# A change to a kernel

A Trainium2 kernel in Tile for eight cores. Each change is traced through the code before it is run; then its result is given, and at the end why.

## The inputs

From the reference program:

~~~python
D_MODEL = 1024
BATCH = 1
SEQ = 128
DEPTH = 2
DEC_BATCH = 1
DEC_SEQ = 512
PAST_LEN = 128
GRID_W = 64
N_HEADS = 8
HEAD_DIM = 64
W_ATT = N_HEADS * HEAD_DIM
NA_ROWS = 8
NA_COLS = 16
NA_SPAN = 2 * NA_COLS
ROPE_BASE = 10000.0
Q_BLOCK = 128
W_CONV = 512
CONV_K = 31
W_POOL = 512
POOL_WINDOWS = (2, 4, 8, 16)
POOL_GROUP = W_POOL // len(POOL_WINDOWS)
W_SGU = 512
SGU_GROUPS = 4
SGU_GROUP_W = W_SGU // SGU_GROUPS
SGU_CHUNK = 128
N_BRANCH = 4
BRANCH_W = 512
N_EXPERTS = 16
EC_CAPACITY = 2
D_EXPERT = 1024
EPS = 1e-6
NEG_INF = -1e30
IN_SIZES = (W_ATT, W_ATT, W_ATT, 2 * W_CONV, W_POOL, W_SGU, W_SGU, N_BRANCH * D_MODEL)
D_IN = sum(IN_SIZES)
IN_SPLITS = tuple(int(s) for s in np.cumsum(IN_SIZES)[:-1])
kernel_name = "hybrid_diffusion_parallel_mixer_step"
~~~

The reference program's inputs, by name, type and shape, before any split over the cores:

~~~text
x_prompt: bfloat16 [1, 128, 1024]
x_sample: bfloat16 [1, 512, 1024]
cache_k: bfloat16 [1, 2, 8, 128, 64]
cache_v: bfloat16 [1, 2, 8, 128, 64]
c: bfloat16 [1, 1024]
c_ctx: bfloat16 [1024]
w_ada: bfloat16 [2, 1024, 6144]
b_ada: bfloat16 [2, 6144]
norm1_g: bfloat16 [2, 1024]
w_in: bfloat16 [2, 1024, 8192]
rpb: bfloat16 [2, 8, 15, 31]
conv_w: bfloat16 [2, 31, 512]
conv_b: bfloat16 [2, 512]
conv_ln_g: bfloat16 [2, 512]
conv_ln_b: bfloat16 [2, 512]
pool_w: bfloat16 [2, 4, 128, 128]
pool_scale: bfloat16 [2, 512]
sgu_ln_g: bfloat16 [2, 512]
sgu_ln_b: bfloat16 [2, 512]
sgu_w: bfloat16 [2, 4, 128, 128]
sgu_b: bfloat16 [2, 4, 128]
w_branch: bfloat16 [2, 4, 512, 1024]
w_out: bfloat16 [2, 1024, 1024]
norm2_g: bfloat16 [2, 1024]
w_router: bfloat16 [2, 1024, 16]
w1: bfloat16 [2, 16, 1024, 1024]
w3: bfloat16 [2, 16, 1024, 1024]
w2: bfloat16 [2, 16, 1024, 1024]
final_g: bfloat16 [1024]
~~~

## The kernel

This version passes the check below. Parts that the changes do not touch are left out, as marked.

~~~python
from contextlib import ExitStack
import numpy as np
import ml_dtypes
from concourse import mybir, bass
BF = mybir.dt.bfloat16
HF = mybir.dt.float16
F32 = mybir.dt.float32
I32 = mybir.dt.int32
ACT = mybir.ActivationFunctionType
ALU = mybir.AluOpType
AX = mybir.AxisListType
RG = [list(range(8))]
SYNC = mybir.DependencyInfo(mybir.DependencyClass.Sync, mybir.DependencyReason.DATA)
ALL = ("core_a", "core_b", "hbm")
T = 640
L = 512
EPS = 1e-6
def input_shard_spec():
    return {
        "w1": (None, ALL, None, None), "w3": (None, ALL, None, None), "w2": (None, ALL, None, None),
        "w_ada": (None, None, ALL), "b_ada": (None, ALL),
        "cache_k": (None, None, ALL, None, None), "cache_v": (None, None, ALL, None, None),
        "rpb": (None, ALL, None, None),
        "conv_w": (None, None, ALL), "conv_b": (None, ALL), "conv_ln_g": (None, ALL), "conv_ln_b": (None, ALL),
        "pool_w": (None, ("core_a", "core_b"), None, "hbm"), "pool_scale": (None, ALL),
        "sgu_ln_g": (None, ALL), "sgu_ln_b": (None, ALL),
        "sgu_w": (None, ("core_a", "core_b"), None, None), "sgu_b": (None, ("core_a", "core_b"), None),
        "w_branch": (None, None, None, ALL), "w_out": (None, None, ALL),
    }
C_I, C_TRI, C_ONE, C_I2, C_PERM, C_BO, C_IOTA, C_VAL, C_NEG, C_OHR = 0, 128, 256, 384, 448, 512, 514, 578, 706, 834
C_OHP = 834 + 1024
C_BF = C_OHP + 256
H_I, H_COS, H_SIN = 0, 128, 640
C_HF = 640 + 512
D_I, D_M64, D_M16 = 0, 128, 129
D_THR, D_ROW = 130, 140
D_F32 = 140 + 256
def _tables():
# ... lines 39 to 81 left out
    pc = np.zeros((8, 128, 40), np.float32)
# ... lines 83 to 87 left out
    for g, w in enumerate((2, 4, 8, 16)):
        def full(n):
            tt = np.arange(n)
            lo = np.clip(tt - w // 2, 0, n - 1)
            hi = np.clip(tt + w - w // 2 - 1, 0, n - 1)
            cnt = hi - lo + 1
            B = ((tt[:, None] >= lo[None]) & (tt[:, None] <= hi[None])) / cnt[None].astype(np.float32)
            return B - np.eye(n)
        B = full(512)
# ... lines 97 to 104 left out
def kernel(tc, ins, outs):
    nc = tc.nc
    pid = nc.partition_id()
    V, S, P, PE, SY = nc.vector, nc.scalar, nc.gpsimd, nc.tensor, nc.sync
    with ExitStack() as es:
        E_ = mybir.EngineType
# ... lines 111 to 114 left out
        pq = es.enter_context(tc.psum_pool(name="pq", bufs=4))
# ... lines 116 to 118 left out
        def big():
            cnt[0] += 1
            return pb.tile([128, 1024], F32, name=f"b{cnt[0]}", tag="b")
        def small(shape=(128, 512), dt=F32):
            cnt[0] += 1
            return pq.tile(list(shape), dt, name=f"s{cnt[0]}", tag="s")
        def at(tag, shape, dt):
            cnt[0] += 1
            return ap.tile(list(shape), dt, name=f"{tag}_{cnt[0]}", tag=tag)
        def wt(tag, shape, dt):
            cnt[0] += 1
            return wk.tile(list(shape), dt, name=f"{tag}_{cnt[0]}", tag=tag)
        def ct(name, shape, dt):
            return cp.tile(list(shape), dt, name=name)
        tbn, tfn, pcn, bandn, thn = _tables()
        THd = nc.inline_tensor(thn, name="THd")
        TH_ = ct("THT", [128, C_HF], HF)
# ... lines 136 to 139 left out
        TB = ct("TB", [128, C_BF], BF)
        TF = ct("TF", [128, D_F32], F32)
        PC = ct("PC", [128, 40], F32)
        BD = ct("BD", [128, 768], HF)
        CC = ct("CC", [128, 2, 8], BF)
        WAs = []
        def load_ada(l):
            WA = wp.tile([128, 8, 768], BF, name=f"WA{l}", tag="w")
            SY.dma_start(out=WA[:], in_=ins["w_ada"][l].rearrange("(p k) n -> p k n", k=8))
            WAs.append(WA)
        SY.dma_start(out=CC[:, 0, :], in_=ins["c"][0, :].rearrange("(p k) -> p k", k=8))
        S.dma_start(out=CC[:, 1, :], in_=ins["c_ctx"][:].rearrange("(p k) -> p k", k=8))
        load_ada(0)
        S.dma_start(out=TB[:, 0:C_VAL], in_=TBd[:, 0:C_VAL])
        PK = ct("PK", [32, 128], BF)
        V.memset(PK[:], 0.0)
        S.dma_start(out=PK[0:12, :], in_=ins["b_ada"][:, :].rearrange("l (i p) -> (l i) p", p=128))
        S.dma_start(out=PK[12:20, :], in_=ins["norm1_g"][0].rearrange("(i p) -> i p", p=128))
        S.dma_start(out=TH_[:, 0:128], in_=THd[:, 0:128])
        X0 = wp.tile([128, 5, 1024], BF, name="X0", tag="w")
        for t in (4, 0, 1, 2, 3):
            (SY if t in (0, 2) else S).dma_start(out=X0[:, t, :], in_=ins["x_prompt"][0] if t == 4 else ins["x_sample"][0, t * 128:(t + 1) * 128, :])
        IB = TB[:, C_I:C_I + 128]
        IH = TH_[:, H_I:H_I + 128]
        ONE = TB[:, C_ONE:C_ONE + 128]
        IF = TF[:, D_I:D_I + 128]
        VEC = ct("VEC", [128, 44], F32)
# ... lines 167 to 171 left out
        def load_vec():
            P.dma_start(out=PK3[0:2, :], in_=ins["norm1_g"][:, bass.ds(pid * 128, 128)])
            P.dma_start(out=PK3[2:4, :], in_=ins["norm2_g"][:, bass.ds(pid * 128, 128)])
            P.dma_start(out=PK3[4:5, :], in_=ins["final_g"][bass.ds(pid * 128, 128)].unsqueeze(0))
            for i, nm in enumerate(("conv_b", "conv_ln_g", "conv_ln_b", "pool_scale")):
                P.dma_start(out=PK2[2 * i:2 * i + 2, :].rearrange("l (h c) -> l h c", h=2), in_=ins[nm][:, :].unsqueeze(1).to_broadcast([2, 2, 64]))
            P.dma_start(out=TF[:], in_=TFd[:, :])
            P.dma_start(out=PC[:], in_=PCd[bass.ds(pid, 1), :, :].rearrange("o p f -> (o p) f"))
        def prep_vec():
            ptr = small((128, 1024), BF)
            PE.transpose(ptr[:, 0:5], PK3[:, :], IB[0:5, 0:5])
            PE.transpose(ptr[:, 12:20], PK2[:, :], IB[0:8, 0:8])
            V.tensor_copy(VEC[:, 20:25], ptr[:, 0:5])
            V.tensor_copy(VEC[:, 32:40], ptr[:, 12:20])
            V.tensor_scalar(out=VEC[:, 40:44], in0=ptr[:, 14:18], scalar1=0.5, scalar2=None, op0=ALU.mult)
        ONEK = ct("ONEK", [128, 1], BF)
        V.memset(ONEK[:], 1.0 / 1024)
        NHALF = ct("NHALF", [128, 8], F32)
        V.memset(NHALF[:], -0.5)
        def powm(dst, x, eps):
            p_, n_ = x.shape
            V.tensor_scalar(out=x, in0=x, scalar1=eps, scalar2=None, op0=ALU.add)
            P.tensor_tensor(out=dst, in0=x, in1=NHALF[0:p_, 0:n_], op=ALU.pow)
        def warm(n):
            w = small()
            for i in range(n):
                PE.matmul(w[:], IB, TB[:, 0:512], start=True, stop=True)
        XG = ct("XG", [128, 8, 650], HF)
        OB = ct("OB", [128, 8, 2, 640], HF)
        MG = ct("MG", [128, 8, 640], HF)
        MD = [ct(f"MD{l}", [128, 8, 12], F32) for l in range(2)]
        SCG = ct("SCG", [112, 8, 12], F32)
        SVG = ct("SVG", [128, 8, 10], F32)
        KVG = ct("KVG", [128, 8, 128], BF)
        LGG = ct("LGG", [128, 8, 85], F32)
        SLG = ct("SLG", [128, 8, 10], F32)
        YL = ct("YL", [128, 8, 128], HF)
        YP = ct("YP", [32, 8, 128], HF)
        XT = ct("XT", [128, 640], F32)
# ... lines 211 to 213 left out
        semi = [0]
        def bc(dst, src, rep=None, rea=None, acq=None):
            s = cc.sems[semi[0]]
            semi[0] += 1
            if rep:
                inc = cc.remote_dma_broadcast_einops(dst, src, remote_sem=s, repeat=rep)
            else:
                inc = cc.remote_dma_broadcast_einops(dst, src, remote_sem=s, rearrange=rea)
            cc.wait_inc(s, inc, acquire=[dst])
        AG = "R p f -> S p R f"
        CF = ct("CF", [128, 2, 8], F32)
        V.tensor_copy(CF[:], CC[:])
        CT_ = ct("CT_", [128, 2, 8], F32)
        S.activation(CT_[:], CF[:], ACT.Tanh, scale=0.5)
        V.scalar_tensor_tensor(out=CT_[:], in0=CT_[:], scalar=1.0, in1=CF[:], op0=ALU.add, op1=ALU.mult)
        CS = ct("CS", [128, 8, 4], BF)
        V.tensor_scalar(out=CS[:, :, 0:2], in0=CT_[:].rearrange("p s k -> p k s"), scalar1=0.5, scalar2=None, op0=ALU.mult)
        V.scalar_tensor_tensor(out=CS[:, :, 2:4], in0=CT_[:].rearrange("p s k -> p k s"), scalar=0.5, in1=CS[:, :, 0:2], op0=ALU.mult, op1=ALU.subtract)
        SELF = [ct(f"SELF{l}", [128, 6, 2], F32) for l in range(2)]
        GS = [ct(f"GS{l}", [128, 2, 2], F32) for l in range(2)]
        def mods(l):
            mods_send(l, mods_mm(l))
        def mods_mm(l):
            pm = small()
            for i in range(6):
                for k in range(8):
                    PE.matmul(pm[:, 4 * i:4 * i + 4], WAs[l][:, k, 128 * i:128 * i + 128], CS[:, k, :], start=k == 0, stop=k == 7)
            return pm
        def mods_send(l, pm):
            ms = ct(f"ms{l}", [128, 6, 2], F32)
            pv = pm[:, 0:24].rearrange("p (i s) -> p i s", s=4)
            V.tensor_tensor(out=ms[:], in0=pv[:, :, 0:2], in1=VEC[:, 6 * l:6 * l + 6].unsqueeze(2).to_broadcast([128, 6, 2]), op=ALU.add)
            last = V.tensor_tensor(out=ms[:], in0=pv[:, :, 2:4], in1=ms[:], op=ALU.add)
            bc(MD[l][:], ms[:].rearrange("p i s -> p (i s)"), rep=AG)
            return last
        def mods_self(l):
            mv = MD[l][:].rearrange("p r f -> p (r f)").rearrange("p (j b s) -> p j s b", b=8, s=2)
            tmp = at("AS", [128, 6, 2, 8], F32)
            for s in range(2):
                V.tensor_tensor(out=tmp[:, :, s, :], in0=mv[:, :, s, :], in1=PC[:, 0:8].unsqueeze(1).to_broadcast([128, 6, 8]), op=ALU.mult)
            V.tensor_reduce(out=SELF[l][:], in_=tmp[:], axis=AX.X, op=ALU.add)
            for nn, (jj, col) in enumerate(((1, 20 + l), (4, 22 + l))):
                V.tensor_scalar(out=GS[l][:, nn, :], in0=SELF[l][:, jj, :], scalar1=1.0, scalar2=VEC[:, col:col + 1], op0=ALU.add, op1=ALU.mult)
            V.tensor_scalar(out=SELF[l][:, 2, :], in0=SELF[l][:, 2, :], scalar1=0.5, scalar2=None, op0=ALU.mult)
        def mcol(l, j, k, s):
            i = (j * 8 + k) * 2 + s
            return MD[l][:].rearrange("p r f -> p (r f)")[:, i:i + 1]
        hist = []
        def paced(dma, depth=2, after=None):
            if len(hist) >= depth:
                tc.add_manual_dep(dma.ins, hist[-depth].ins.name, SYNC, reason="pace")
            if after is not None:
                tc.add_manual_dep(dma.ins, after.ins.name, SYNC, reason="window")
            hist.append(dma)
            return dma
        EW = {}
        def load_expert(nm, l, e, after=None):
            t = wp.tile([128, 8, 1024], BF, name=f"{nm}_{l}_{e}", tag="w")
            for q in range(4):
                paced(SY.dma_start(out=t[:, 2 * q:2 * q + 2], in_=ins[nm][l, e, 256 * q:256 * q + 256].rearrange("(k p) f -> p k f", p=128)), after=after)
            EW[nm, l, e] = t
        WINT = ct("WINT", [128, 8, 1152], BF)
        WBT = ct("WBT", [128, 2, 8, 128], BF)
        WOT = ct("WOT", [128, 8, 128], BF)
        W = WINT
        WSEG = ((384, 1536), (320, 1536), (64, 2048), (128, 3072), (0, 0), (192, 512), (256, 1024), (448, 3584))
        def load_win(l, which, after=None, pace=True):
            wv = ins["w_in"][l].rearrange("(k p) c -> p k c", p=128)
            def f(d):
                if pace:
                    paced(d, after=after)
                elif after is not None:
                    tc.add_manual_dep(d.ins, after.ins.name, SYNC, reason="window")
# ... lines 287 to 294 left out
        def load_wbo(l, after=None):
            for hf, sl, n in ((0, 0, 1), (1, 0, 2), (0, 1, 0), (1, 1, 3)):
                paced(SY.dma_start(out=WBT[hf * 64:hf * 64 + 64, sl, :, :], in_=ins["w_branch"][l, n].rearrange("(r c) d -> c r d", c=64)), after=after)
            paced(SY.dma_start(out=WOT[:], in_=ins["w_out"][l].rearrange("(k p) d -> p k d", p=128)), after=after)
        SM = {}
        def load_small(l, part):
            d = SM.setdefault(l, {})
            def ld(nm, shape, src, dt=BF):
                t = ct(f"{nm}{l}", shape, dt)
                SY.dma_start(out=t[:], in_=src)
                d[nm] = t
            if part == 0:
                t = ct(f"cw{l}", [31, 2, 64], BF)
                SY.dma_start(out=t[:], in_=ins["conv_w"][l].unsqueeze(1).to_broadcast([31, 2, 64]))
                d["cw"] = t
                ld("ck", [128, 64], ins["cache_k"][0, l, 0])
                ld("sgw", [128, 128], ins["sgu_w"][l, 0])
                ld("wr", [128, 8, 16], ins["w_router"][l].rearrange("(k p) e -> p k e", p=128))
                ld("wro", [128, 16], ins["w_router"][l, bass.ds(pid * 128, 128), :])
                return
            t = ct(f"lr{l}", [128, 265], BF)
            base = scr[l, 0:1]
            SY.dma_start(out=t[:], in_=bass.AP(tensor=base.tensor, offset=base.offset, ap=[[31, 8], [1, 16], [1, 265]]))
            d["lr"] = t
            ld("pw", [128, 64], ins["pool_w"][l, 0])
            ld("cv", [128, 64], ins["cache_v"][0, l, 0])
            ld("sgb", [1, 128], ins["sgu_b"][l, 0:1, :])
            t = ct(f"rows{l}", [128, 2, 64], BF)
            SY.dma_start(out=t[:, 0, :], in_=ins["sgu_ln_g"][l].partition_broadcast(128))
            SY.dma_start(out=t[:, 1, :], in_=ins["sgu_ln_b"][l].partition_broadcast(128))
            d["rows"] = t
        def prep_pe(l):
# ... lines 327 to 329 left out
            PE.transpose(pt[0:64, 0:128], d["ck"][:], IB)
            PE.transpose(pt[:, 128:256], d["sgw"][:], IB)
            tp = ct(f"tp{l}", [128, 34], BF)
            V.memset(tp[:], 0.0)
# ... lines 334 to 344 left out
        BIAS = ct("bias", [128, 4, 8, 32], BF)
        def build17(l):
            tp = SM[l]["tp"]
            for s in range(2):
                P.tensor_tensor(out=W17[:, :, s * 64:s * 64 + 64], in0=tp[:, (1 - s):(1 - s) + 33:2].unsqueeze(2).to_broadcast([128, 17, 64]),
                                in1=TB[:, C_I2:C_I2 + 64].unsqueeze(1).to_broadcast([128, 17, 64]), op=ALU.mult)
        def build_bias(l, V=V):
            lr = SM[l]["lr"]
            for n, off in enumerate((0, -8, -8, -16)):
                lv = lr[:, off + 16:off + 16 + 248]
                lv = bass.AP(tensor=lv.tensor, offset=lv.offset, ap=[lv.ap[0], [31, 8], [1, 32]])
                V.tensor_tensor(out=BIAS[:, n], in0=lv, in1=TB[:, C_VAL + 32 * n:C_VAL + 32 * n + 32].unsqueeze(1).to_broadcast([128, 8, 32]), op=ALU.mult)
                V.tensor_tensor(out=BIAS[:, n], in0=BIAS[:, n], in1=TB[:, C_NEG + 32 * n:C_NEG + 32 * n + 32].unsqueeze(1).to_broadcast([128, 8, 32]), op=ALU.add)
        scr = nc.dram_tensor("rpbpad", [2, 512], BF, kind="Internal")
        ZR = at("XR", [2, 512], BF)
# ... lines 360 to 372 left out
        XN0 = wp.tile([128, 5, 1024], HF, name="XN0", tag="w")
        r0 = ct("r0", [128, 5], F32)
        V.tensor_scalar(out=ss0[:], in0=ss0[:], scalar1=1.0 / 1024, scalar2=None, op0=ALU.mult)
        powm(r0[:], ss0[:], EPS)
        load_win(0, 5, after=ms_i, pace=False)
        SY.dma_start(out=ZR[:, 16:481], in_=ins["rpb"][:, 0].rearrange("l a b -> l (a b)"))
        load_small(0, 0)
        SY.dma_start(out=TH_[0:64, 128:C_HF], in_=THd[0:64, 128:C_HF])
        SY.dma_start(out=BD[:], in_=BDd[bass.ds(pid // 2, 1), :, :].rearrange("o p f -> (o p) f"))
        SY.dma_start(out=TB[:, C_VAL:C_OHR], in_=TBd[:, C_VAL:C_OHR])
        SY.dma_start(out=scr[:, :], in_=ZR[:])
        XO = at("UQ", [128, 5, 128], BF)
        SY.dma_start(out=XO[:, 0:4, :], in_=ins["x_sample"][0, :, bass.ds(pid * 128, 128)].rearrange("(t p) d -> p t d", p=128))
        SY.dma_start(out=XO[:, 4, :], in_=ins["x_prompt"][0, :, bass.ds(pid * 128, 128)])
        load_small(0, 1)
        load_win(0, 1)
        SY.dma_start(out=TB[0:16, C_OHR:C_BF], in_=TBd[0:16, C_OHR:C_BF])
        load_ada(1)
        load_wbo(0)
# ... lines 392 to 400 left out
        for s in range(2):
            V.scalar_tensor_tensor(out=GS0[:, :, s], in0=m1[:, :, s], scalar=1.0, in1=VEC[:, 12:20], op0=ALU.add, op1=ALU.mult)
        pa0 = big()
        def first_proj(k):
            PE.matmul(pa0[:, 0:512], W[:, k, 320:448], XG[:, k, 0:512], start=k == 0, stop=k == 7)
            PE.matmul(pa0[:, 512:640], W[:, k, 320:448], XG[:, k, 512:640], start=k == 0, stop=k == 7)
        for k in range(8):
            pt = small((128, 1024), HF)
# ... lines 409 to 412 left out
            if k % 2 == 0:
                V.tensor_scalar(out=XG[:, k, 0:512], in0=pt[:, 0:512], scalar1=GS0[:, k, 0:1], scalar2=mcol(0, 0, k, 0), op0=ALU.mult, op1=ALU.add)
                V.tensor_scalar(out=XG[:, k, 512:640], in0=pt[:, 512:640], scalar1=GS0[:, k, 1:2], scalar2=mcol(0, 0, k, 1), op0=ALU.mult, op1=ALU.add)
            else:
                S.activation(XG[:, k, 0:512], pt[:, 0:512], ACT.Identity, scale=GS0[:, k, 0:1], bias=mcol(0, 0, k, 0))
                S.activation(XG[:, k, 512:640], pt[:, 512:640], ACT.Identity, scale=GS0[:, k, 1:2], bias=mcol(0, 0, k, 1))
        for k in (5, 6, 7):
            first_proj(k)
        def startup_prep():
            prep_pe(0)
            prep_vec()
            build17(0)
            build_bias(0, P)
        load_expert("w1", 0, 0)
        def ssq_cols(out, x, eng=S):
            sq = at("tz", [128, 640], BF)
            S.activation(sq[:], x, ACT.Square)
            for t in range(5):
                PE.matmul(out[:, t:t + 1], sq[:, 128 * t:128 * t + 128], ONEK[:], start=True, stop=True)
        def hilo(dst, ps):
            d = dst[:, 640:650].bitcast(BF)
            V.tensor_copy(d[:, 0:5], ps[:, 0:5])
            V.tensor_tensor(out=d[:, 5:10], in0=ps[:, 0:5], in1=d[:, 0:5], op=ALU.subtract)
        def sumss(dst):
            t10 = wt("t10", [128, 10], F32)
            V.tensor_reduce(out=t10[:], in_=XG[:, :, 640:650].bitcast(BF).rearrange("p r t -> p t r"), axis=AX.X, op=ALU.add)
            return V.tensor_tensor(out=dst[:], in0=t10[:, 0:5], in1=t10[:, 5:10], op=ALU.add)
        def colbcast(dst, col, rows=128):
            PE.transpose(dst, col.to_broadcast([rows, 128]), IF[0:rows, 0:rows])
        def rstd(src, tag, dt=F32):
            o = at(tag, [128, 5], dt)
            powm(o[:], src[:], EPS)
            return o
        KG = 0.7978845608028654
        SPAN = (0, 8, 24, 32)
        SEG = ((0, 512), (512, 640))
        CT = {"a": (320, 0), "gu": (64, 1), "qg": (0, 2), "kv": (192, 3), "g0": (640, 4), "g1": (768, 5), "g2": (896, 6), "g3": (1024, 7)}
        E1 = {}
        def e1_pe():
            SH = at("SH", [128, 8, 2], HF)
            V.tensor_copy(SH[:], MD[1][:].rearrange("p r f -> p (r f)")[:, 0:16].rearrange("p (b s) -> p b s", s=2))
            pcc = small()
            for (w0, j) in list(CT.values())[:4]:
                for k in range(8):
                    PE.matmul(pcc[:, 2 * j:2 * j + 2], W[:, k, w0:w0 + 128], SH[:, k, :], start=k == 0, stop=k == 7)
            pcr = small()
            for s in range(2):
                for k in range(8):
                    PE.matmul(pcr[:, 64 * s:64 * s + 64], SH[:, k, s:s + 1].to_broadcast([128, 128]), W[:, k, 448:512], start=k == 0, stop=k == 7)
            E1["ps"] = (SH, pcc, pcr)
        def e1_evac():
            SH, pcc, pcr = E1["ps"]
            CCOL = at("CCOL", [128, 8, 2], F32)
            CHALF = at("CHALF", [128, 8, 2], F32)
            V.tensor_copy(CCOL[:, 0:4].rearrange("p j s -> p (j s)"), pcc[:, 0:8])
            V.tensor_scalar(out=CHALF[:, 0:4], in0=CCOL[:, 0:4], scalar1=0.5, scalar2=None, op0=ALU.mult)
            CROW = at("CROW", [128, 2, 64], F32)
            V.tensor_copy(CROW[:].rearrange("p s c -> p (s c)"), pcr[:, 0:128])
            E1["v"] = (SH, CCOL, CHALF, CROW)
        PIECE = ((0, 256), (256, 512), (512, 640))
        TL = {}
# ... lines 474 to 507 left out
        for l in range(2):
            D = SM[l]
            CCOL = CHALF = CROW = rr = None
            if l == 1:
# ... lines 512 to 516 left out
                SH, CCOL, CHALF, CROW = E1["v"]
# ... lines 518 to 528 left out
            def bcast_r():
                pr = small((128, 1024), HF)
                for t in range(5):
                    PE.transpose(pr[:, 128 * t:128 * t + 128], rh[:, t:t + 1].to_broadcast([128, 128]), IH)
                S.copy(R1[:], pr[:, 0:640])
            def proj(name):
                w0, j = CT[name]
                p = big()
                for k in range(8):
                    PE.matmul(p[:, 0:512], W[:, k, w0:w0 + 128], XG[:, k, 0:512], start=k == 0, stop=k == 7)
                    PE.matmul(p[:, 512:640], W[:, k, w0:w0 + 128], XG[:, k, 512:640], start=k == 0, stop=k == 7)
                return p
            def scaled(p):
                if l == 0:
                    return p
                t = wt("pt", [128, 640], HF)
                V.tensor_tensor(out=t[:], in0=p[:, 0:640], in1=R1[:], op=ALU.mult)
                return t
            def segs(step=1, off=0):
                if l == 0:
                    return ((0, slice(off, 640, step), slice(0, 640 // step)),)
                return tuple((s, slice(a + off, b, step), slice(a // step, b // step)) for s, (a, b) in enumerate(SEG))
            def tanh_half(out, src, j, p0=0, p1=128, step=1, off=0):
                for s, i_, o_ in segs(step, off):
                    kw = {} if l == 0 else dict(bias=CHALF[p0:p1, j, s:s + 1])
                    S.activation(out[p0:p1, o_], src[p0:p1, i_], ACT.Tanh, scale=0.5, **kw)
# ... lines 555 to 570 left out
            Y = at("Y", [128, 352], HF)
            P.memset(Y[:], 0.0)
            AS = at("AS", [128, 320], HF)
            UQB = at("UT", [128, 640], HF)
            UT, QB = UQB, UQB[0:64, :]
            TH = at("TH", [128, 320], HF)
            GT = at("GT", [128, 4, 640], HF)
# ... lines 578 to 583 left out
            ZS = MG[:, 0, :].rearrange("p (t c) -> p t c", c=128)
            VS = MG[:, 1, :].bitcast(F32).rearrange("p (t c) -> p t c", c=64)
            VQ = MG[:, 2, :].bitcast(F32).rearrange("p (t c) -> p t c", c=64)
            def tok(t):
                pz = small()
                for k in range(8):
                    PE.matmul(pz[:, 0:192], XG[:, k, 128 * t:128 * t + 128], W[:, k, 448:640], start=k == 0, stop=k == 7)
                if l == 0:
                    V.tensor_copy(VS[:, t, :], pz[:, 0:64])
                    S.copy(ZS[:, t, :], pz[:, 64:192])
                else:
                    V.scalar_tensor_tensor(out=VS[:, t, :], in0=pz[:, 0:64], scalar=rr[:, t:t + 1], in1=CROW[:, t // 4, :], op0=ALU.mult, op1=ALU.add)
                    S.activation(ZS[:, t, :], pz[:, 64:192], ACT.Copy, scale=rr[:, t:t + 1])
            for t in range(3):
                tok(t)
            t_ = scaled(p)
            for hf in range(2):
                addc(S, AS, t_, 0, 64 * hf, 64 * hf + 64, 2, hf)
            t_ = scaled(pgu)
            tanh_half(TH, t_, 1, 0, 64, 2, 0)
            addc(V, UT, t_, 1, 64, 128)
            for t in range(3, 5):
                tok(t)
            S.activation(VQ, VS, ACT.Square)
            t_ = scaled(proj("qg"))
            tanh_half(TH, t_, 2, 64, 128, 2, 1)
            addc(S if l == 0 else V, UQB, t_, 2, 0, 64, mul=0.125)
            V.scalar_tensor_tensor(out=Y[:, 8:264], in0=TH[:, 0:256], scalar=1.0, in1=AS[:, 0:256], op0=ALU.add, op1=ALU.mult)
# ... lines 612 to 614 left out
            UQ = at("XR", [128, 640], F32)
            u = UT[64:128, :]
            uq = UQ[64:128, :]
            KB = MG[:, 4, :]
            pkv = proj("kv")
            KR = MG[0:64, 5, 0:512]
            QR = MG[0:64, 6, 0:512].rearrange("p (n r c) -> p n r c", r=8, c=16)
            QP = MG[0:64, 7, 0:512].rearrange("p (n r c) -> p n r c", r=8, c=16)
            VK = MG[:, 5:7, 0:512].rearrange("p a (b c) -> p a b c", c=256)
            def unperm(tl):
                return tl.rearrange("p n r c -> p r n c")[:, ::-1, :, ::-1]
            shq = "p (r n c) -> p r n c"
            S.copy(unperm(QP), QB[:, 0:512].rearrange(shq, r=8, n=4))
            t_ = scaled(pkv)
            if l == 1:
                addc(V, KB, t_, 3)
            V.scalar_tensor_tensor(out=VS, in0=VQ, scalar=1.0, in1=VS, op0=ALU.add, op1=ALU.mult)
            SV = at("SV", [128, 10], F32)
# ... lines 633 to 637 left out
            V.tensor_reduce(out=SV[:, 5:10], in_=VQ, axis=AX.X, op=ALU.add)
            V.tensor_scalar(out=SV[:], in0=SV[:], scalar1=1.0 / 512, scalar2=None, op0=ALU.mult)
            bc(SVG[:], SV[:], rep=AG)
            vv = KB[64:128, 0:512].rearrange("p (r c) -> p r c", c=64)
            for n in range(4):
                P.tensor_copy(VK[64:128, n // 2, n % 2].rearrange("p (r c) -> p r c", c=32), vv[:, :, SPAN[n]:SPAN[n] + 32])
            pc = small()
            pk, pqq = small(), small()
            for m in range(17):
                if m == 9:
                    PE.matmul(pqq[0:64, :], TB[0:64, C_PERM:C_PERM + 64], QB[:, 0:512], start=True, stop=True)
                    PE.matmul(pk[0:64, :], TB[0:64, C_PERM:C_PERM + 64], KB[0:64, 0:512], start=True, stop=True)
                PE.matmul(pc[:, 0:336], W17[:, m, :], Y[:, m:m + 336], start=m == 0, stop=m == 16)
            YC = at("YC", [128, 2, 336], HF)
            cb = VEC[:, 32 + l:33 + l]
            S.activation(YC[:, 0, :], pc[:, 0:336], ACT.Identity, bias=cb)
            S.activation(YC[:, 1, :].bitcast(BF), pc[:, 0:336], ACT.Square, bias=cb)
            COS, SIN = TH_[0:64, H_COS:H_COS + 512], TH_[0:64, H_SIN:H_SIN + 512]
            def rotary(src, ps_, dst):
                ta = at("acc", [64, 512], HF)
                tb_ = at("cn", [64, 512], HF)
                V.tensor_tensor(out=ta[:], in0=src, in1=COS, op=ALU.mult)
                V.tensor_tensor(out=tb_[:], in0=ps_[0:64, :], in1=SIN, op=ALU.mult)
                if dst is None:
                    V.tensor_tensor(out=KR, in0=ta[:], in1=tb_[:], op=ALU.add)
                else:
                    V.tensor_tensor(out=unperm(QR), in0=ta[:].rearrange(shq, r=8, n=4), in1=tb_[:].rearrange(shq, r=8, n=4), op=ALU.add)
            rotary(QB[:, 0:512], pqq, QR)
            rotary(KB[0:64, 0:512], pk, None)
            pd = big()
            for j in range(4):
                parts = [(j, 2 if j == 0 else (4 if j == 3 else 3))]
                if j > 0:
                    parts.append((j - 1, 0))
                if j < 3:
                    parts.append((j + 1, 1))
                for n_, (i, bsel) in enumerate(parts):
                    PE.matmul(pd[:, 128 * j:128 * j + 128], ZS[:, i, :], BD[:, 128 * bsel:128 * bsel + 128], start=n_ == 0, stop=n_ == len(parts) - 1)
            PE.matmul(pd[:, 512:640], ZS[:, 4, :], BD[:, 640:768], start=True, stop=True)
            DT = MG[:, 3, :]
            pvt = small((128, 1024), HF)
            PE.transpose(pvt[:, 512:576], KB[64:128, 512:640], IH[64:128, 64:128])
            for n in range(4):
                for ch in range(2):
                    g = n * 2 + ch
                    PE.transpose(pvt[:, 64 * g:64 * g + 64], VK[64:128, n // 2, n % 2, 128 * ch:128 * ch + 128], IH[64:128, 64:128])
            pst = small()
            for q in range(2):
                for ch in range(3):
                    o = q * 6 + ch * 2
                    PE.matmul(pst[0:112, o:o + 2], (YC[:, 0, :] if q == 0 else YC[:, 1, :].bitcast(BF))[:, 112 * ch:112 * ch + 112], TB[:, C_BO:C_BO + 2], start=True, stop=True)
            SC = at("SC", [112, 12], F32)
            V.tensor_copy(SC[:], pst[0:112, 0:12])
            bc(SCG[:], SC[:], rep=AG)
            S.copy(DT[:], pd[:, 0:640])
            VP = at("VP", [128, 640], HF)
            S.copy(VP[:, 0:576], pvt[:, 0:576])
            KV = at("KV", [128, 128], BF)
            V.tensor_copy(KV[:, 0:64], pvt[:, 512:576])
            if l == 0:
                px = small((128, 1024), BF)
                for t in range(5):
                    PE.transpose(px[:, 128 * t:128 * t + 128], XO[:, t, :], IB)
                S.copy(XT[:], px[:, 0:640])
            else:
                pcg = small()
                for (w0, j) in list(CT.values())[4:]:
                    for k in range(8):
                        PE.matmul(pcg[:, 2 * j:2 * j + 2], W[:, k, w0:w0 + 128], SH[:, k, :], start=k == 0, stop=k == 7)
                V.tensor_scalar(out=CHALF[:, 4:8].rearrange("p j s -> p (j s)"), in0=pcg[:, 8:16], scalar1=0.5, scalar2=None, op0=ALU.mult)
            gt_ = {}
            def gate_mm(n):
                gt_[n] = proj(f"g{n}")
            def gate_ev(n):
                tanh_half(GT[:, n, :], scaled(gt_[n]), 4 + n)
            st_ = {}
            def score(n):
                psc = small()
                if n < 4:
                    qr = QR[:, n].rearrange("p r c -> p (r c)")
                    PE.matmul(psc[:, 0:256], qr, KR.rearrange("p (r c) -> p r c", c=64)[:, :, SPAN[n]:SPAN[n] + 32], start=True, stop=False)
                    PE.matmul(psc[:, 0:256], IB, BIAS[:, n].rearrange("p a b -> p (a b)"), start=False, stop=True)
                    PE.matmul(psc[:, 256:384], QP[:, n].rearrange("p r c -> p (r c)"), D["ckt"][:], start=True, stop=True)
                else:
                    PE.matmul(psc[:, 0:128], QB[:, 512:640], KB[0:64, 512:640], start=True, stop=True)
                nk = 384 if n < 4 else 128
                V.tensor_reduce(out=SX[:, n:n + 1], in_=psc[:, 0:nk], axis=AX.X, op=ALU.max, negate=True)
                pe = at(("pe0", "pe1", "tz", "UQ", "pe4")[n], [128, nk], HF)
                S.activation(pe[:, 0:nk], psc[:, 0:nk], ACT.Exp, bias=SX[:, n:n + 1], accum_out=SX[:, 5 + n:6 + n])
                st_[n] = (nk, pe)
            def probs(n):
                nk, pe = st_[n]
                V.reciprocal(SX[:, 10 + n:11 + n], SX[:, 5 + n:6 + n])
                V.tensor_scalar(out=pe[:, 0:nk], in0=pe[:, 0:nk], scalar1=SX[:, 10 + n:11 + n], scalar2=None, op0=ALU.mult)
            def trans(n):
                nk, pe = st_[n]
                ptt = small((128, 1024), HF)
                for kk in range(nk // 128):
                    PE.transpose(ptt[:, 128 * kk:128 * kk + 128], pe[:, 128 * kk:128 * kk + 128], IH)
                PT = at("pt4", [128, 128], HF) if n == 4 else (wt("PT", [128, 384], HF) if n < 2 else MG[:, 4 * (n - 2), 0:384])
                S.copy(PT[:, 0:nk], ptt[:, 0:nk])
                st_[n] = (nk, PT)
            def pv(n):
                nk, PT = st_[n]
                po = small()
                vs = [VP[:, 128 * n:128 * n + 64], VP[:, 128 * n + 64:128 * n + 128], D["cv"][:]] if n < 4 else [VP[:, 512:576]]
                nkk = nk // 128
                for kk in range(nkk):
                    PE.matmul(po[0:64, 0:128], vs[kk], PT[:, 128 * kk:128 * kk + 128], start=kk == 0, stop=kk == nkk - 1)
                if n < 4:
                    ov = OPA[0:64, 0:512].rearrange("p (r n c) -> p n r c", r=8, n=4)[:, n, ::-1, ::-1]
                    V.tensor_copy(ov, po[0:64, 0:128].rearrange("p (r c) -> p r c", c=16))
                else:
                    V.tensor_copy(OPA[0:64, 512:640], po[0:64, 0:128])
            SX = at("SX", [128, 15], F32)
            OPA = at("OP", [128, 640], HF)
            pkt = small((128, 1024), HF)
            PE.transpose(pkt[:, 0:64], KB[0:64, 512:640], IH[0:64, 0:64])
            V.tensor_copy(KV[:, 64:128], pkt[:, 0:64])
            score(4)
            score(0)
            score(1)
            score(2)
            score(3)
            pp = big()
            PE.matmul(pp[64:128, 0:512], D["pw"][:], DT[:, 0:512], start=True, stop=True)
            PE.matmul(pp[64:128, 512:640], D["pw"][:], DT[:, 512:640], start=True, stop=True)
            gate_mm(0)
            S.activation(OPA[64:128, :], pp[64:128, 0:640], ACT.Copy, scale=VEC[64:128, 38 + l:39 + l])
            s2 = at("s2", [128, 10], F32)
            V.tensor_reduce(out=s2[:], in_=SVG[:].rearrange("p r f -> p f r"), axis=AX.X, op=ALU.add)
            v2 = at("v2", [128, 5], F32)
            V.tensor_tensor(out=v2[:], in0=s2[:, 0:5], in1=s2[:, 0:5], op=ALU.mult)
            V.tensor_tensor(out=v2[:], in0=s2[:, 5:10], in1=v2[:], op=ALU.subtract)
# ... lines 772 to 776 left out
            st = at("st", [112, 12], F32)
            V.tensor_reduce(out=st[:], in_=SCG[:].rearrange("p r f -> p f r"), axis=AX.X, op=ALU.add)
            va = at("va", [112, 6], F32)
            V.tensor_tensor(out=va[:], in0=st[:, 0:6], in1=st[:, 0:6], op=ALU.mult)
            V.tensor_tensor(out=va[:], in0=st[:, 6:12], in1=va[:], op=ALU.subtract)
            rsf = at("rsf", [112, 6], F32)
            powm(rsf[:], va[:], EPS)
            bc(OB[64:128, :, 0, :], OPA[64:128, :], rep=AG)
            bc(KVG[:], KV[:], rep=AG)
            for n in (4, 0, 1, 2, 3):
                probs(n)
            VH = MG[:, 2, :].rearrange("p (t b c) -> p t b c", b=2, c=64)[:, :, 0, :]
            for t in range(5):
                S.activation(VH[:, t, :], VS[:, t, :], ACT.Identity, scale=rv[:, t:t + 1], bias=nm[:, t:t + 1])
            rs = at("rs", [112, 12], HF)
            V.tensor_copy(rs[:, 0:6], rsf[:])
            V.tensor_tensor(out=rs[:, 6:12], in0=rsf[:], in1=st[:, 0:6], op=ALU.mult)
            for n in (4, 0, 1, 2, 3):
                trans(n)
            g0s = scaled(gt_[0])
            VG = at("VG", [128, 5, 64], HF)
            V.tensor_tensor(out=VG[:], in0=VH, in1=D["rows"][:, 0:1, :].to_broadcast([128, 5, 64]), op=ALU.mult)
            V.tensor_tensor(out=VG[:], in0=VG[:], in1=D["rows"][:, 1:2, :].to_broadcast([128, 5, 64]), op=ALU.add)
            pAB = big()
            pA, pB = pAB[:, 0:336], pAB[:, 512:848]
            for q, pt in ((0, pA), (1, pB)):
                for ch in range(3):
                    for s_ in range(2):
                        j = 6 * q + 2 * ch + s_
                        PE.matmul(pt[64 * s_:64 * s_ + 64, 112 * ch:112 * ch + 112], rs[:, j:j + 1].to_broadcast([112, 64]), IH[0:112, 0:112], start=True, stop=True)
            for n in (4, 0, 1, 2, 3):
                pv(n)
            tanh_half(GT[:, 0, :], g0s, 4)
            bc(OB[0:64, :, 1, :], OPA[0:64, :], rep=AG)
            cn = at("cn", [128, 336], F32)
            V.tensor_tensor(out=cn[:], in0=YC[:, 0, :], in1=pA, op=ALU.mult)
            V.tensor_tensor(out=cn[:], in0=cn[:], in1=pB, op=ALU.subtract)
            V.tensor_scalar(out=cn[:], in0=cn[:], scalar1=VEC[:, 40 + l:41 + l], scalar2=VEC[:, 42 + l:43 + l], op0=ALU.mult, op1=ALU.add)
# ... lines 815 to 818 left out
            OC = at("OC", [128, 320], HF)
            V.scalar_tensor_tensor(out=OC[:, 0:256], in0=tz[:, 0:256], scalar=1.0, in1=cn[:, 0:256], op0=ALU.add, op1=ALU.mult)
            V.scalar_tensor_tensor(out=OC[:, 256:320], in0=tz[:, 272:336], scalar=1.0, in1=cn[:, 272:336], op0=ALU.add, op1=ALU.mult)
            for s in range(2):
                bc(OB[0:64, :, 0, 320 * s:320 * s + 320], OC[64 * s:64 * s + 64, :], rep=AG)
            V.scalar_tensor_tensor(out=u, in0=uq, scalar=1.0, in1=u, op0=ALU.add, op1=ALU.mult)
            pmx = [small(), small()]
            for t in range(5):
                dst = pmx[t // 4][64:128, 128 * (t % 4):128 * (t % 4) + 128]
                PE.matmul(dst, VG[:, t, :], D["sgt"][:], start=True, stop=False)
                PE.matmul(dst, ONE[0:1, 0:64], D["sgb"][:], start=False, stop=True)
            gate_mm(1)
            OS = at("UQ", [128, 640], HF)
            for i, (a, b) in enumerate(SEG):
                os_i = V.scalar_tensor_tensor(out=OS[64:128, a:b], in0=UT[64:128, a:b], scalar=0.5, in1=pmx[i][64:128, 0:b - a], op0=ALU.mult, op1=ALU.mult)
            bc(OB[64:128, :, 1, :], OS[64:128, :], rep=AG)
            if l == 0:
                load_expert("w3", 0, 0, after=os_i)
                mods_self(0)
            gate_ev(1)
            gate_mm(2)
            gate_ev(2)
            gate_mm(3)
            gate_ev(3)
            MM = at("VP", [128, 640], HF)
            HALF = ((0, 384), (384, 640))
            for h, (t0, t1) in enumerate(HALF):
                n_ = t1 - t0
                if h == 0:
                    blo, bhi = big(), big()
                    pts = ((blo[:, 0:n_], bhi[:, 0:n_]), (blo[:, 512:512 + n_], bhi[:, 512:512 + n_]))
                else:
# ... lines 851 to 853 left out
                T = [T4[:, i, 0:n_] for i in range(4)]
                for sl in range(2):
# ... lines 856 to 866 left out
                    for hf in range(2):
                        i = 2 * sl + hf
                        V.scalar_tensor_tensor(out=T[i], in0=GT[:, (1, 2, 0, 3)[i], hs], scalar=1.0, in1=pts[sl][hf], op0=ALU.add, op1=ALU.mult)
                    V.tensor_tensor(out=T[2 * sl], in0=T[2 * sl], in1=T[2 * sl + 1], op=ALU.add)
                V.tensor_tensor(out=MM[:, hs], in0=T[0], in1=T[2], op=ALU.add)
                bc(MG[:, :, hs], MM[:, hs], rep=AG)
            psw = small()
            for k in range(8):
# ... lines 875 to 879 left out
            for st_i in range(2):
                PE.matmul(psw2[:, 16 * st_i:16 * st_i + 16], TF[0:2, D_ROW + 128 * st_i:D_ROW + 128 * st_i + 128], sw[:], start=True, stop=True)
            SW = at("SW", [128, 5, 16], F32)
            V.tensor_copy(SW[:, 0:4, :], psw2[:, 0:16].unsqueeze(1).to_broadcast([128, 4, 16]))
            V.tensor_copy(SW[:, 4, :], psw2[:, 16:32])
            XR = at("XR", [128, 640], F32)
            plg = [small(), small()]
            sq = at("tz", [128, 640], BF)
            LP = at("LP", [128, 85], F32)
            HS = at("UQ", [128, 640], HF)
# ... lines 890 to 933 left out
            AF = at("AF", [128, 5, 2], F32)
            V.reciprocal(lm[:], lm[:])
            V.tensor_tensor(out=AF[:], in0=lz[:, :, bass.ds(pid * 2, 2)], in1=lm[:].unsqueeze(2).to_broadcast([128, 5, 2]), op=ALU.mult)
            AN = at("AN", [128, 5], F32)
# ... lines 938 to 942 left out
            CN = at("CN", [128, 5, 2], F32)
            MK = at("MK", [128, 5, 2], BF)
# ... lines 945 to 976 left out
            SEL = at("OP", [128, 5, 2, 64], BF)
            sel_i = V.tensor_tensor(out=SEL[:].rearrange("p t e s -> p (t e) s"), in0=TB[:, C_IOTA:C_IOTA + 64].unsqueeze(1).to_broadcast([128, 10, 64]),
                                    in1=SLt[:].unsqueeze(2).to_broadcast([128, 10, 64]), op=ALU.is_equal)
            XS = at("GT", [128, 8, 2, 80], HF)
# ... lines 981 to 995 left out
            GG = {}
            ST = MG[:, :, 0:512]
            SP = MG[0:32, :, 512:640]
            def sel_t(g, eng=V):
                pr_ = big()
                for i in range(2):
                    r = 2 * g + i
                    PE.matmul(pr_[:, 512 * i:512 * i + 512], TB[0:16, C_OHR + 128 * r:C_OHR + 128 * r + 128], SLT[:, 0:512], start=True, stop=True)
                V.tensor_scalar(out=ST[:, 2 * g:2 * g + 2, :], in0=pr_[:].rearrange("p (r t) -> p r t", t=512), scalar1=TF[:, D_M64:D_M64 + 1], scalar2=None, op0=ALU.is_equal)
            def sel_p():
                pr2 = big()
                for r in range(8):
                    PE.matmul(pr2[0:32, 128 * r:128 * r + 128], TB[0:16, C_OHP + 32 * r:C_OHP + 32 * r + 32], SLT[:, 512:640], start=True, stop=True)
                V.tensor_scalar(out=SP, in0=pr2[0:32, :].rearrange("p (r t) -> p r t", t=128), scalar1=TF[0:32, D_M16:D_M16 + 1], scalar2=None, op0=ALU.is_equal)
            def up(e, extra=()):
                W1, W3 = EW["w1", l, e], EW["w3", l, e]
                G = wt("G", [128, 8, 80], HF)
# ... lines 1013 to 1027 left out
            def down(e):
                W2, G = EW["w2", l, e], GG[e]
                YS = wt("YS", [80, 8, 128], HF)
# ... lines 1031 to 1041 left out
            SLC = at("SLC", [128, 5, 16], F32)
            V.tensor_copy(SLC[:].rearrange("p t (r e) -> p t r e", e=2), SLG[:].rearrange("p r (t e) -> p t r e", e=2))
            AH = at("AH", [128, 10, 2], BF)
# ... lines 1045 to 1048 left out
            GV = at("GV", [128, 2], F32)
# ... lines 1050 to 1057 left out
            SLT = at("SLT", [16, 640], BF)
# ... lines 1059 to 1090 left out
        FO = wp.tile([128, 5, 1024], BF, name="FO", tag="w")
        ob = OB[:].rearrange("p r a b -> p r (a b)")
        rf, rr, tn = at("r1", [128, 5], F32), at("rr", [128, 5], F32), at("t10f", [128, 10], F32)
        def stats(h):
            t0, t1 = PIECE[h]
            n, t = (t1 - t0) // 128, t0 // 128
            tq = tn[:, 4 * h:4 * h + 2 * n]
            V.tensor_reduce(out=tq, in_=ob[:, :, 320 * h + 128 * n:320 * h + 130 * n].bitcast(BF).rearrange("p r t -> p t r"), axis=AX.X, op=ALU.add)
            V.tensor_tensor(out=rf[:, t:t + n], in0=tq[:, 0:n], in1=tq[:, n:2 * n], op=ALU.add)
            powm(rr[:, t:t + n], rf[:, t:t + n], EPS)
        def emit(h):
            t0, t1 = PIECE[h]
            for t in range(t0 // 128, t1 // 128):
                o = 320 * h + 128 * t - t0
                V.tensor_scalar(out=FO[:, t, :].rearrange("p (r d) -> p r d", d=128), in0=ob[:, :, o:o + 128], scalar1=rr[:, t:t + 1], scalar2=None, op0=ALU.mult)
                dst = outs[0][0] if t == 4 else outs[1][0, 128 * t:128 * t + 128, :]
                SY.dma_start(out=dst, in_=FO[:, t, :])
# ... lines 1108 to 1114 left out
~~~

## The check

Each version is built for the chip and then run in the instruction-level simulator with its race detector on. The run must end, and the outputs must be finite and agree with the reference within bounds. A version can fail by a data race, a semaphore race, a deadlock, NaN or inf, wrong values, a read of memory that it has not written, or a refusal by the build. The simulator fills memory that was never written with NaN and refuses most reads of bytes that still belong to an earlier tile. Tile gives a tile its slot at its first write; tiles of one tag take their slots in the order in which the code first writes them, while other ready work may be reordered; a deadlock over slots is found when the kernel is built.

## Change 1, to the kernel above

~~~diff
--- before.py
+++ after.py
@@ -641,8 +641,7 @@
             vv = KB[64:128, 0:512].rearrange("p (r c) -> p r c", c=64)
             for n in range(4):
                 P.tensor_copy(VK[64:128, n // 2, n % 2].rearrange("p (r c) -> p r c", c=32), vv[:, :, SPAN[n]:SPAN[n] + 32])
-            pc = small()
-            pk, pqq = small(), small()
+            pqq, pc, pk = small(), small(), small()
             for m in range(17):
                 if m == 9:
                     PE.matmul(pqq[0:64, :], TB[0:64, C_PERM:C_PERM + 64], QB[:, 0:512], start=True, stop=True)
@@ -675,41 +674,13 @@
                     PE.matmul(pd[:, 128 * j:128 * j + 128], ZS[:, i, :], BD[:, 128 * bsel:128 * bsel + 128], start=n_ == 0, stop=n_ == len(parts) - 1)
             PE.matmul(pd[:, 512:640], ZS[:, 4, :], BD[:, 640:768], start=True, stop=True)
             DT = MG[:, 3, :]
+            SX = at("SX", [128, 15], F32)
             pvt = small((128, 1024), HF)
             PE.transpose(pvt[:, 512:576], KB[64:128, 512:640], IH[64:128, 64:128])
             for n in range(4):
                 for ch in range(2):
                     g = n * 2 + ch
                     PE.transpose(pvt[:, 64 * g:64 * g + 64], VK[64:128, n // 2, n % 2, 128 * ch:128 * ch + 128], IH[64:128, 64:128])
-            pst = small()
-            for q in range(2):
-                for ch in range(3):
-                    o = q * 6 + ch * 2
-                    PE.matmul(pst[0:112, o:o + 2], (YC[:, 0, :] if q == 0 else YC[:, 1, :].bitcast(BF))[:, 112 * ch:112 * ch + 112], TB[:, C_BO:C_BO + 2], start=True, stop=True)
-            SC = at("SC", [112, 12], F32)
-            V.tensor_copy(SC[:], pst[0:112, 0:12])
-            bc(SCG[:], SC[:], rep=AG)
-            S.copy(DT[:], pd[:, 0:640])
-            VP = at("VP", [128, 640], HF)
-            S.copy(VP[:, 0:576], pvt[:, 0:576])
-            KV = at("KV", [128, 128], BF)
-            V.tensor_copy(KV[:, 0:64], pvt[:, 512:576])
-            if l == 0:
-                px = small((128, 1024), BF)
-                for t in range(5):
-                    PE.transpose(px[:, 128 * t:128 * t + 128], XO[:, t, :], IB)
-                S.copy(XT[:], px[:, 0:640])
-            else:
-                pcg = small()
-                for (w0, j) in list(CT.values())[4:]:
-                    for k in range(8):
-                        PE.matmul(pcg[:, 2 * j:2 * j + 2], W[:, k, w0:w0 + 128], SH[:, k, :], start=k == 0, stop=k == 7)
-                V.tensor_scalar(out=CHALF[:, 4:8].rearrange("p j s -> p (j s)"), in0=pcg[:, 8:16], scalar1=0.5, scalar2=None, op0=ALU.mult)
-            gt_ = {}
-            def gate_mm(n):
-                gt_[n] = proj(f"g{n}")
-            def gate_ev(n):
-                tanh_half(GT[:, n, :], scaled(gt_[n]), 4 + n)
             st_ = {}
             def score(n):
                 psc = small()
@@ -725,6 +696,25 @@
                 pe = at(("pe0", "pe1", "tz", "UQ", "pe4")[n], [128, nk], HF)
                 S.activation(pe[:, 0:nk], psc[:, 0:nk], ACT.Exp, bias=SX[:, n:n + 1], accum_out=SX[:, 5 + n:6 + n])
                 st_[n] = (nk, pe)
+            score(4)
+            pst = small()
+            for q in range(2):
+                for ch in range(3):
+                    o = q * 6 + ch * 2
+                    PE.matmul(pst[0:112, o:o + 2], (YC[:, 0, :] if q == 0 else YC[:, 1, :].bitcast(BF))[:, 112 * ch:112 * ch + 112], TB[:, C_BO:C_BO + 2], start=True, stop=True)
+            SC = at("SC", [112, 12], F32)
+            V.tensor_copy(SC[:], pst[0:112, 0:12])
+            bc(SCG[:], SC[:], rep=AG)
+            VP = at("VP", [128, 640], HF)
+            S.copy(VP[:, 0:576], pvt[:, 0:576])
+            S.copy(DT[:], pd[:, 0:640])
+            KV = at("KV", [128, 128], BF)
+            V.tensor_copy(KV[:, 0:64], pvt[:, 512:576])
+            gt_ = {}
+            def gate_mm(n):
+                gt_[n] = proj(f"g{n}")
+            def gate_ev(n):
+                tanh_half(GT[:, n, :], scaled(gt_[n]), 4 + n)
             def probs(n):
                 nk, pe = st_[n]
                 V.reciprocal(SX[:, 10 + n:11 + n], SX[:, 5 + n:6 + n])
@@ -749,12 +739,10 @@
                     V.tensor_copy(ov, po[0:64, 0:128].rearrange("p (r c) -> p r c", c=16))
                 else:
                     V.tensor_copy(OPA[0:64, 512:640], po[0:64, 0:128])
-            SX = at("SX", [128, 15], F32)
             OPA = at("OP", [128, 640], HF)
             pkt = small((128, 1024), HF)
             PE.transpose(pkt[:, 0:64], KB[0:64, 512:640], IH[0:64, 0:64])
             V.tensor_copy(KV[:, 64:128], pkt[:, 0:64])
-            score(4)
             score(0)
             score(1)
             score(2)
@@ -762,7 +750,19 @@
             pp = big()
             PE.matmul(pp[64:128, 0:512], D["pw"][:], DT[:, 0:512], start=True, stop=True)
             PE.matmul(pp[64:128, 512:640], D["pw"][:], DT[:, 512:640], start=True, stop=True)
-            gate_mm(0)
+            if l == 0:
+                gate_mm(0)
+            else:
+                pcg = small()
+                w0 = CT["g0"][0]
+                gt_[0] = pg0 = big()
+                gcol = list(CT.values())[4:]
+                for k in range(8):
+                    PE.matmul(pg0[:, 0:512], W[:, k, w0:w0 + 128], XG[:, k, 0:512], start=k == 0, stop=k == 7)
+                    PE.matmul(pg0[:, 512:640], W[:, k, w0:w0 + 128], XG[:, k, 512:640], start=k == 0, stop=k == 7)
+                    v, j = gcol[k // 2]
+                    for k2 in range(4 * (k % 2), 4 * (k % 2) + 4):
+                        PE.matmul(pcg[:, 2 * j:2 * j + 2], W[:, k2, v:v + 128], SH[:, k2, :], start=k2 == 0, stop=k2 == 7)
             S.activation(OPA[64:128, :], pp[64:128, 0:640], ACT.Copy, scale=VEC[64:128, 38 + l:39 + l])
             s2 = at("s2", [128, 10], F32)
             V.tensor_reduce(out=s2[:], in_=SVG[:].rearrange("p r f -> p f r"), axis=AX.X, op=ALU.add)
@@ -793,6 +793,8 @@
             V.tensor_tensor(out=rs[:, 6:12], in0=rsf[:], in1=st[:, 0:6], op=ALU.mult)
             for n in (4, 0, 1, 2, 3):
                 trans(n)
+            if l == 1:
+                V.tensor_scalar(out=CHALF[:, 4:8].rearrange("p j s -> p (j s)"), in0=pcg[:, 8:16], scalar1=0.5, scalar2=None, op0=ALU.mult)
             g0s = scaled(gt_[0])
             VG = at("VG", [128, 5, 64], HF)
             V.tensor_tensor(out=VG[:], in0=VH, in1=D["rows"][:, 0:1, :].to_broadcast([128, 5, 64]), op=ALU.mult)
@@ -828,6 +830,11 @@
                 PE.matmul(dst, VG[:, t, :], D["sgt"][:], start=True, stop=False)
                 PE.matmul(dst, ONE[0:1, 0:64], D["sgb"][:], start=False, stop=True)
             gate_mm(1)
+            if l == 0:
+                px = small((128, 1024), BF)
+                for t in range(5):
+                    PE.transpose(px[:, 128 * t:128 * t + 128], XO[:, t, :], IB)
+                S.copy(XT[:], px[:, 0:640])
             OS = at("UQ", [128, 640], HF)
             for i, (a, b) in enumerate(SEG):
                 os_i = V.scalar_tensor_tensor(out=OS[64:128, a:b], in0=UT[64:128, a:b], scalar=0.5, in1=pmx[i][64:128, 0:b - a], op0=ALU.mult, op1=ALU.mult)
~~~

### Trace

1. Hunks in order.
 - Hunk 1: `pqq, pc, pk = small(), small(), small()`, tag "s" of pool `pq` (`bufs=4`).
 - Hunk 2: `SX` is created earlier. The pst, SC, VP, DT, KV block is moved down. The px/XT block (l == 0) and the pcg block (l == 1) leave this place.
 - Hunk 3: `score(4)` comes before `pst`, and VP is copied before DT.
 - Hunk 4: the old `SX` line and the old `score(4)` are removed.
 - Hunk 5: for l == 1, `pcg` (tag "s") is interleaved with the g0 projection into `pg0` (tag "b").
 - Hunk 6: the CHALF scaling follows the `trans` loop.
 - Hunk 7: px/XT for l == 0 is placed after `gate_mm(1)`. It reads `XO`, tag "UQ".

2. Hunk 1. The three tiles have the same shape and type, and the order of `tile()` calls gives no slot. The first writes come in the m loop: pc at m=0, then pqq and pk at m=9, pc ending at m=16. Can the three starve each other? They are three one-bank tiles against four slots, and none waits on another's evacuation. Nothing changes here.

3. `SX` and `score(4)`. `score(4)` reads `QB[:, 512:640]` and `KB[0:64, 512:640]`. QB comes from `addc(... UQB, t_, 2, 0, 64 ...)`. KB for l == 1 is from `addc(V, KB, t_, 3)`; its l == 0 writer is not printed, but `rotary(KB[0:64, 0:512], pk, None)` and the earlier transpose `KB[64:128, 512:640]` already stand after it. SX columns 4 and 9 are written by the reduce and by `accum_out` before `probs(4)` reads column 9. `SX` is now created ahead of `score`, so the closure finds it. The "s" first writes now go pc, pqq, pk, pvt, psc4, pst. psc4 takes a slot freed by pc, pqq or pk, whose readers (YC activations, rotary) need neither psc4 nor pst. That closes.

4. VP before DT: the two ScalarE copies read pvt and pd, separate tiles, and write tag "VP" and `MG[:, 3, :]`. `pp` reads DT later. No bytes are shared.

5. Hunk 5, l == 1. k=0: pg0 gets both segments, then `gcol[0]`, j=4, k2 0..3. k=1: j=4, k2 4..7 with `stop` at 7. k=4: j=6, k2 0..3. k=7: j=7, k2 4..7. Each column pair opens with `start` at k2=0 and closes at k2=7 before the next pair opens. Does a later `start` in pcg's bank destroy a finished pair? The Trainium skill, PSUM page, states that first_mm clears written bits of the bank and not its data, and no finished pair is accumulated again. pg0 lies in other banks, and its two segments, 0:512 and 512:640 fp32, fall in two banks, so its groups do not clear one another. pcg columns 8..15 are all written before `in0=pcg[:, 8:16]` reads them. SH was written in `e1_pe` before this. That place is sound.

6. Hunk 6. pcg stays live over `trans`, which needs five `ptt` tiles of tag "s". The CHALF operation reads only pcg and CCOL-independent bytes, writes `CHALF[:, 4:8]`, and depends on no ptt, so pcg can be released without them. `tanh_half(GT[:, 0, :], g0s, 4)` reads CHALF after that line. VectorE with one PSUM input and an SBUF output is legal.

7. Hunk 7, the moved read of XO. `XO = at("UQ", [128, 5, 128], BF)` is first written by DMA before the layer loop. Its readers were `PE.transpose(px[:, 128 * t:128 * t + 128], XO[:, t, :], IB)`, t=0..4, which stood ahead of all scores. Who else takes tag "UQ"? `pe = at(("pe0", "pe1", "tz", "UQ", "pe4")[n], ...)` takes it at n=3, then `OS = at("UQ", ...)`, then `HS`. In the new code for l == 0 the order is: XO written, `score(3)` writes pe3 in "UQ", `trans(3)` reads pe3, `pv`, pmx, `gate_mm(1)`, and only then px reads XO.

8. Does pe3 need XO's slot? If the pool `ap` has one slot per tag, the Exp activation of `score(3)` must wait until XO is released, which means after the five px transposes. The line that makes `ap` is among 111 to 118, left out. What the printed lines show: `at` tags are chosen by hand for disjoint lifetimes. The pe tiles of the five scores, which are all live together, get five different tags, and `PT` for n=0 and 1 comes from the other pool through `wt("PT", ...)`, with n=2 and 3 put into MG. That second usage is how a pool of two slots is used, and the first is how a pool of one slot is used. With two slots under "UQ", pe3 would take the second, and there would be no fault here.

9. Could the px transposes be hoisted ahead of `score(3)`'s Exp, since XO and IB are ready? px is `small((128, 1024), BF)`, tag "s". Tiles of one tag are first written in code order, so px's first write comes after that of every earlier "s" tile. Among them is the `ptt` of `trans(3)`, whose first write is `PE.transpose(ptt[...], pe[...], IH)` with pe = pe3.

10. Following the chain for l == 0 with one slot:
 - Exp of score 3 waits for the slot of "UQ".
 - That slot waits for the px transposes to release XO.
 - px's first write waits for ptt of n=3 to be written.
 - That ptt waits for Exp of score 3.

 The four "s" slots do not help, for the order of first writes and not the count closes the circle. In the old code px's first write stood before psc of any score, so XO was free in time.

11. Rest of hunk 7: px, once reached, would be a third "s" tile beside pmx's two, within four. XT is read only later in the printed parts. The px output is BF from a BF input, as a transpose requires. No further fault there.

12. Weighing. PSUM order, the interleaved groups and the CHALF move all close. What remains is the read of XO moved past `score(3)`, whose pe shares tag "UQ". With one slot per `at` tag, which the choice of tags supports, the cycle is fixed by the order of tags and holds on every schedule, so it would be found while the kernel is built. The forecast is a deadlock over slots, the doubt being only the unprinted slot count of `ap`.

Verdict before the run: it deadlocks (chance of passing: 6 in 100).

### Result

The version deadlocked.

~~~text
concourse.bass_interp.DeadlockException: Deadlock detected!
Tile UQ_58_696 (needed by I-697, InstActivation from kernel.py::697) is waiting for a slot of tag 'UQ' of pool 'act' (bufs=1); all of that tag's slots are held by UQ_4_277.
Tile s75_776 (needed by I-777, InstMatmult from kernel.py::726) is waiting for a slot of tag 's' of pool 'pq' (bufs=4); all of that tag's slots are held by s57_691, s69_760, s71_764, s73_770.
If the tiles on a line above must be live at the same time, raise bufs= for their tag or give some of them another tag.
Core 0, ins I-718, InstActivation from kernel.py::766 deadlocked waiting for instruction I-697, InstActivation from kernel.py::697 to start in instruction I-718
Core 0, ins I-738, InstRemoteDMABroadcastHostgenTriggerAnt from kernel.py::219 deadlocked waiting for instruction I-718, InstActivation from kernel.py::766 to complete in instruction I-738
Core 0, ins I-739, InstRemoteWaitInc from kernel.py::222 deadlocked waiting for instruction I-738, InstRemoteDMABroadcastHostgenTriggerAnt from kernel.py::219 to complete in instruction I-739
Core 0, ins I-740, InstRemoteDMABroadcastHostgenTriggerAnt from kernel.py::219 deadlocked waiting for instruction I-739, InstRemoteWaitInc from kernel.py::222 to start in instruction I-740
Core 0, ins I-741, InstRemoteWaitInc from kernel.py::222 deadlocked waiting for instruction I-740, InstRemoteDMABroadcastHostgenTriggerAnt from kernel.py::219 to complete in instruction I-741
Core 0, ins I-750, InstReciprocal from kernel.py::720 deadlocked waiting for instruction I-697, InstActivation from kernel.py::697 to complete in instruction I-750
Core 0, ins I-751, InstTensorScalarPtr from kernel.py::721 deadlocked waiting for instruction I-697, InstActivation from kernel.py::697 to complete in instruction I-751
Core 0, ins I-751, InstTensorScalarPtr from kernel.py::721 deadlocked waiting for instruction I-750, InstReciprocal from kernel.py::720 to complete in instruction I-751
[cut]
~~~

## Trying a fix

Steps 8 to 10 found it: `UQ_4_277` is `XO`, `UQ_58_696` is pe of `score(3)`, and `bufs=1` settles the slot count. The moved px block is the trigger. `XO` needs a slot that outlives the scores; tag "SLT" printed use begins later, at equal size.

~~~diff
--- before.py
+++ after.py
@@ -382,5 +382,5 @@
         SY.dma_start(out=TB[:, C_VAL:C_OHR], in_=TBd[:, C_VAL:C_OHR])
         SY.dma_start(out=scr[:, :], in_=ZR[:])
-        XO = at("UQ", [128, 5, 128], BF)
+        XO = at("SLT", [128, 5, 128], BF)
         SY.dma_start(out=XO[:, 0:4, :], in_=ins["x_sample"][0, :, bass.ds(pid * 128, 128)].rearrange("(t p) d -> p t d", p=128))
         SY.dma_start(out=XO[:, 4, :], in_=ins["x_prompt"][0, :, bass.ds(pid * 128, 128)])
~~~

`XO` leaves "UQ", so pe3 and `OS` no longer wait for px. `SLT` is written after px in layer 0. Both tiles take 1280 bytes per partition, so no space is added; tag "XR" already mixes partition counts. The px output is the third "s" tile beside pmx's two, within four. The remaining risks are an unprinted earlier tile of tag "SLT" and a second fault that the deadlock hid. Chance of passing: 85 in 100.

The patched version passed the check.

The pass confirms that `XO` under "SLT" ends the wait and that no second fault was hidden; it was not run on a chip. It cures the fault and keeps every move of the change. It gives up the sharing of "UQ": the first write of tile `SLT` at l == 0 must now wait for px. That no left-out line takes the tag earlier was a guess; the pass shows only that no such tile stands in the way. Moving px ahead of `score(3)` would likely serve too, at the price of part of the change.

## Why change 1 failed

The rule that decides the case: a tile holds its slot until its last access has finished, here its last reader, and with one slot per tag the next tile's first write waits for it. It comes from the message and the code. In the original kernel px stood before every score, so `XO` had been read before pe of `score(3)` asked for the slot. The build stops while the instructions are being ordered, so no program exists and nothing reaches a chip.

The trace in hindsight. The forecast was right, and by the real cause: steps 7 to 10 decided it.

Step 11 is loose in "XT is read only later in the printed parts": the printed lines only create and write XT, and no printed line reads it, so its readers stand in left-out lines. The pass shows no reader harmed by the move.

Step 8 rested on a left-out line for the slot count of `ap` and reasoned from the choice of tags; the message settles it with `bufs=1`.

Step 10 put the block at px behind the ptt of n=3. That circle holds, but the message stops earlier: by the name counter its waiting "s" tile is the ptt of `trans(2)`, with all four "s" slots held by psc of `score(3)` and the ptt tiles of n = 4, 0 and 1. Their copies are likely stuck on ScalarE behind the waiting Exp. The patched version passed, so no second fault stood behind this one.

To carry over. When a tile's last reader is moved later, list every other tile of its tag whose first write now falls before that reader, and, where the tag has no slot to spare, check whether the reader must wait for one of them, for example through its inputs, the slot of its output, the order of first writes in its output's tag or the order of its engine's queue.
